# A change to a kernel

A Trainium2 kernel in Tile. Each change is traced through the code before it is run; then its result is given, and at the end why.

## The inputs

From the reference program:

~~~python
D_MODEL = 1024
BATCH = 1
SEQ = 256
DEPTH = 2
HEAD_DIM = 64
GDN_WIDTH = 3 * D_MODEL // 8
CONV_WIDTH = D_MODEL // 4
FOX_WIDTH = D_MODEL - GDN_WIDTH - CONV_WIDTH
MIX_WIDTH = GDN_WIDTH + CONV_WIDTH + FOX_WIDTH
GDN_HEADS = GDN_WIDTH // HEAD_DIM
FOX_HEADS = FOX_WIDTH // HEAD_DIM
GDN_SHORT_CONV = 4
GDN_CHUNK = 64
CONV_KERNEL = 31
FOX_BLOCK = 128
FFN_DENSE = ((8 * D_MODEL // 3 + 127) // 128) * 128
N_EXPERTS = 8
TOP_K = 2
FFN_EXPERT = 7 * D_MODEL // 2
MOE_BLOCK = 128
N_DENSE = (DEPTH + 1) // 2
N_MOE = DEPTH // 2
DEEPNORM_ALPHA = (2 * DEPTH) ** 0.25
DEEPNORM_BETA = (8 * DEPTH) ** -0.25
LN_EPS = 1e-5
NORM_EPS = 1e-6
IN_SIZES = (GDN_WIDTH, GDN_WIDTH, GDN_WIDTH, GDN_HEADS, GDN_HEADS, GDN_WIDTH,
            2 * CONV_WIDTH,
            FOX_WIDTH, FOX_WIDTH, FOX_WIDTH, FOX_HEADS)
IN_COLS = sum(IN_SIZES)
kernel_name = 'hybrid_gdn_conformer_fox_moe_deepnorm'
~~~

The reference program's inputs, by name, type and shape:

~~~text
x: float32 [1, 256, 1024]
w_in: float32 [2, 1024, 3218]
mix_scale: float32 [2, 1024]
w_out: float32 [2, 1024, 1024]
gdn_conv_w: float32 [2, 4, 1152]
gdn_a_log: float32 [2, 6]
gdn_dt_bias: float32 [2, 6]
gdn_norm_w: float32 [2, 64]
cnv_dw_w: float32 [2, 31, 256]
cnv_dw_b: float32 [2, 256]
cnv_ln_g: float32 [2, 256]
cnv_ln_b: float32 [2, 256]
fox_f_bias: float32 [2, 6]
ln_mix_g: float32 [2, 1024]
ln_mix_b: float32 [2, 1024]
ln_ffn_g: float32 [2, 1024]
ln_ffn_b: float32 [2, 1024]
ffn_w1: float32 [1, 1024, 2816]
ffn_w3: float32 [1, 1024, 2816]
ffn_w2: float32 [1, 2816, 1024]
moe_router: float32 [1, 1024, 8]
moe_w1: float32 [1, 8, 1024, 3584]
moe_w3: float32 [1, 8, 1024, 3584]
moe_w2: float32 [1, 8, 3584, 1024]
~~~

## The kernel

This version passes the check below. Parts that the changes do not touch are left out, as marked.

~~~python
from contextlib import ExitStack, nullcontext
import concourse.bass as bass
import concourse.tile as tile
from concourse import mybir
from concourse._compat import with_exitstack
F32 = mybir.dt.float32
F32R = mybir.dt.float32r
I32 = mybir.dt.int32
AF = mybir.ActivationFunctionType
OP = mybir.AluOpType
AX = mybir.AxisListType
PSUM = bass.MemoryType.PSUM
D = 1024
SEQ = 256
NB = 2
HD = 64
H = 6
# ... lines 18 to 23 stand in the diff
ORDER = 'TQVGFKkRCab'
TURNS = [None] + [0] * 21
FFN_DENSE = 2816
FFN_EXPERT = 3584
NE = 8
ALPHA = 4.0 ** 0.25
LN_EPS = 1e-5
NORM_EPS = 1e-6
BIG = 1.0e30
C_Q, C_K, C_V, C_DEC, C_GATE, C_GLU = 0, 384, 768, 1152, 1164, 1548
C_FQ, C_FK, C_FV = 2060, 2444, 2828
R_C4, R_C31, R_CB, R_LG, R_LB, R_MS, R_NW, R_ROWS = 0, 36, 98, 100, 102, 104, 112, 113
@with_exitstack
def tile_hybrid_decoder(ctx: ExitStack, tc: tile.TileContext, x_in, w_in, mix_scale, w_out, gdn_conv_w,
                        gdn_a_log, gdn_dt_bias, gdn_norm_w, cnv_dw_w, cnv_dw_b, cnv_ln_g, cnv_ln_b,
                        fox_f_bias, ln_mix_g, ln_mix_b, ln_ffn_g, ln_ffn_b, ffn_w1, ffn_w3, ffn_w2,
                        moe_router, moe_w1, moe_w3, moe_w2, out, stop=None):
# ... lines 41 to 46 stand in the diff
    def more_weights(name):
        stack = ctx.enter_context(ExitStack())
        wp["more"] = stack.enter_context(tc.tile_pool(name=name, bufs=1, side="right", reuse_waits="tile"))
        wp["stack"] = stack
# ... lines 51 to 78 stand in the diff
    V.tensor_scalar(id64, jp, 0.0, None, op0=OP.is_equal)
    V.tensor_scalar(msk_dt, up64, 2.0 * BIG, -BIG, op0=OP.mult, op1=OP.add)
    ci = tmp.tile([128, 64], I32, name="ci")
    ri = tmp.tile([128, 64], I32, name="ri")
    G.iota(ci, pattern=[[1, 64]], base=0, channel_multiplier=0)
    G.iota(ri, pattern=[[0, 64]], base=0, channel_multiplier=1)
    V.tensor_scalar(ri, ri, 63, None, op0=OP.bitwise_and)
    V.tensor_tensor(ri, ri, ci, op=OP.bitwise_xor)
    xr = tmp.tile([128, 64], F32, name="xr")
    V.tensor_copy(xr, ri)
    xlo_ = tmp.tile([128, 64], F32, name="xlo_")
    V.tensor_scalar(xlo_, jp, 0.0, None, op0=OP.is_lt)
# ... lines 91 to 106 stand in the diff
    mhalf = cst.tile([128, 16], F32, name="mhalf")
    V.memset(mhalf, -0.5)
    xt = cst.tile([128, NB, D], F32, name="xt")
    for b in range(NB):
# ... lines 111 to 123 stand in the diff
                        bass.AP(tensor=t.tensor, offset=t.offset + l * H, ap=[[0, 128], [1, H]]))
        q.dma_start(rows[R_C31:R_CB], cnv_dw_w[l].rearrange("k (i c) -> (k i) c", c=128))
        q.dma_start(rows[R_CB:R_LG], cnv_dw_b[l].rearrange("(i c) -> i c", c=128))
        q.dma_start(rows[R_LG:R_LB], cnv_ln_g[l].rearrange("(i c) -> i c", c=128))
        q.dma_start(rows[R_LB:R_MS], cnv_ln_b[l].rearrange("(i c) -> i c", c=128))
        q.dma_start(rows[R_MS:R_NW], mix_scale[l].rearrange("(i c) -> i c", c=128))
        for s in range(2):
            q.dma_start(rows[R_NW:R_ROWS, 64 * s:64 * s + 64], gdn_norm_w[l].rearrange("(o c) -> o c", o=1))
        return rows
    def turn_params(l, rows, p):
        T.transpose(p[:, :R_ROWS], rows, ident[:R_ROWS, :R_ROWS])
        V.tensor_copy(par[l][:, :R_ROWS], p[:, :R_ROWS])
        V.tensor_scalar(par[l][:, R_MS:R_MS + 3], par[l][:, R_MS:R_MS + 3], par[l][:, R_NW:R_NW + 1], None,
                        op0=OP.mult)
        V.tensor_scalar(par[l][:, R_C31:R_CB], par[l][:, R_C31:R_CB], 0.5, None, op0=OP.mult)
        S.activation(small[l][:, 0:6], small[l][:, 0:6], AF.Exp)
        V.tensor_scalar(small[l][:, 0:6], small[l][:, 0:6], -1.0, None, op0=OP.mult)
    def bcast_row(dst, src_row):
        nc.gpsimd.dma_start(dst, bass.AP(tensor=src_row.tensor, offset=src_row.offset, ap=[[0, 128], [1, D]]))
    rows_ = [load_params(0, nc.scalar), None]
# ... lines 144 to 160 stand in the diff
            T.matmul(o, a[0], b[0], start=first and i == 0, stop=False)
            if wide:
                T.matmul(o, a[1], b[0], start=False, stop=False)
            else:
                T.matmul(o, a[0], b[1], start=False, stop=False)
        for i, (a, b) in enumerate(terms):
            if wide:
                T.matmul(o, a[0], b[1], start=False, stop=last and i == n - 1)
            else:
                T.matmul(o, a[1], b[0], start=False, stop=last and i == n - 1)
    def rsqrt_small(dst, src, n, eps, scale, pool):
        V.tensor_scalar(dst, src, scale, eps, op0=OP.mult, op1=OP.add)
        G.tensor_tensor(dst, dst, mhalf[:, :n], op=OP.pow)
    xhl = [cst.tile([128, 8, SEQ], F32R, name=n) for n in ("xth", "xtl")]
    def transpose_x(b, mk):
        for g in range(2):
            p = mk()
            for j in range(4):
                k = 4 * g + j
                T.transpose(p[:, j * 128:(j + 1) * 128], xt[:, b, k * 128:(k + 1) * 128], ident)
            pv = p.rearrange("p (j t) -> p j t", j=4)
            hi = xhl[0][:, 4 * g:4 * g + 4, b * 128:(b + 1) * 128]
            lo = xhl[1][:, 4 * g:4 * g + 4, b * 128:(b + 1) * 128]
            S.activation(hi, pv, AF.Copy)
            V.tensor_sub(lo, pv, hi.bitcast(F32))
    def layer_norm_block(b, y, gam, bet, lp):
        xb = xt[:, b, :]
        r = lp.tile([128, D], F32, name="lnr", tag="lnr", bufs=2) if y else xb
        for h, yy in enumerate(y or ()):
            V.scalar_tensor_tensor(r[:, 512 * h:512 * h + 512], xb[:, 512 * h:512 * h + 512], ALPHA, yy,
                                   op0=OP.mult, op1=OP.add)
        st = lp.tile([128, 2, 6], F32, name="lnst", tag="lnst", bufs=2)
        for h in range(2):
            V.bn_stats(st[:, h, :], r[:, 512 * h:512 * h + 512])
        mv = lp.tile([128, 2], F32, name="lnmv", tag="lnmv", bufs=2)
        V.bn_aggr(mv, st)
        rs = lp.tile([128, 1], F32, name="lnrs", tag="lnrs", bufs=2)
        rsqrt_small(rs, mv[:, 1:2], 1, LN_EPS, 1.0, lp)
        V.scalar_tensor_tensor(r, r, mv[:, 0:1], gam, op0=OP.subtract, op1=OP.mult)
        V.scalar_tensor_tensor(xb, r, rs, bet, op0=OP.mult, op1=OP.add)
    def store_x(src):
        for b in range(NB):
            nc.sync.dma_start(out[0, b * 128:(b + 1) * 128, :], src[:, b, :])
    def mixer(l):
        W = w_in[l].rearrange("(j p) c -> p j c", p=128)
        P = par[l]
        if wp["more"]:
            fewer_weights()
        with ExitStack() as es:
            mp = es.enter_context(tc.tile_pool(name=f"mixed{l}", bufs=1, reuse_waits="tile"))
            ps = es.enter_context(tc.tile_pool(name=f"mps{l}", bufs=1, space=PSUM, reuse_waits="tile"))
            inner = es.enter_context(ExitStack())
            gp = inner.enter_context(tc.tile_pool(name=f"mix{l}", bufs=1, reuse_waits="tile"))
# ... lines 214 to 223 left out
            mix = [mp.tile([128, 8, SEQ], F32R, name=n, tag=n) for n in ("mxh", "mxl")]
            def put_mixed(i, t, src, f):
                hi, lo = mix[0][:, i, t], mix[1][:, i, t]
                S.activation(hi, src, AF.Copy, scale=f)
                V.scalar_tensor_tensor(lo, src, f, hi.bitcast(F32), op0=OP.mult, op1=OP.subtract)
            turns = []
            def in_turn():
                k = turns.pop(0) if turns else None
                return nullcontext() if k is None else tc.issue_after(chain[min(k, len(chain) - 1)])
            def proj_tiles(c0, n, use):
                i = 0
                while i < n:
                    k = min(2, n - i)
                    w = load(W[:, :, c0 + 128 * i:c0 + 128 * (i + k)], 8, 128 * k)
                    for a in range(k):
                        p = pj()
                        with in_turn():
                            mm3(p[:, :SEQ], [((w[0][:, j, a * 128:a * 128 + 128], w[1][:, j, a * 128:a * 128 + 128]),
                                              (xhl[0][:, j, :], xhl[1][:, j, :])) for j in range(8)],
                                True, True, False)
                        use(i + a, p[:, :SEQ])
                    i += k
            def proj_tok(c0, n, use):
                w = load(W[:, :, c0:c0 + n], 8, n)
                for b in range(NB):
                    p = pj()
                    t = slice(b * 128, b * 128 + 128)
                    with in_turn():
                        mm3(p[:, :n], [((xhl[0][:, j, t], xhl[1][:, j, t]), (w[0][:, j, :], w[1][:, j, :]))
# ... lines 253 to 255 left out
            gs = gp.tile([128, NB, GW], F32, name="gs")
            def use_dz(b, p):
                V.tensor_copy(dz[:, b, :], p[:, 0:12])
                S.activation(gs[:, b, 0:244], p[:, 12:256], AF.Silu)
            proj_tok(C_DEC, 256, use_dz)
            sm = small[l]
            def softplus(dst, z, n):
                e = gp.tile([128, NB, 6], F32, name="spe", tag="spe", bufs=2)
                V.scalar_tensor_tensor(e, z, -1.0, z, op0=OP.mult, op1=OP.min)
                S.activation(e, e, AF.Exp)
                S.activation(e, e, AF.Ln, bias=1.0)
                V.scalar_tensor_tensor(dst, z, 0.0, e, op0=OP.max, op1=OP.add)
            gg = gp.tile([128, NB, H], F32, name="gg")
            V.tensor_add(dz[:, :, 0:6], dz[:, :, 0:6], sm[:, None, 6:12].to_broadcast([128, NB, H]))
            softplus(gg, dz[:, :, 0:6], 6)
            V.tensor_mul(gg, gg, sm[:, None, 0:6].to_broadcast([128, NB, H]))
            bet = gp.tile([128, NB, H], F32, name="bet")
            S.activation(bet, dz[:, :, 6:12], AF.Exp, scale=-1.0)
# ... lines 274 to 277 left out
            for b in range(NB):
                T.matmul(pg[:, 12 * b:12 * b + 6], ubd, gg[:, b, :], start=True, stop=True)
                T.matmul(pg[:, 12 * b + 6:12 * b + 12], bd, gg[:, b, :], start=True, stop=True)
            V.tensor_copy(gcs.rearrange("p b k h -> p (b k h)"), pg[:, :24])
            egc = gp.tile([128, NB, H], F32, name="egc")
            S.activation(egc, gcs[:, :, 0, :], AF.Exp)
            egd = gp.tile([128, NB, H], F32, name="egd")
            V.tensor_sub(egd, gcs[:, :, 1, :], gcs[:, :, 0, :])
            S.activation(egd, egd, AF.Exp)
            egl = gp.tile([128, 4, 3], F32, name="egl")
            pg = g1()
            for b in range(NB):
                for p in range(2):
                    for hp in range(2):
                        T.matmul(pg[64 * hp:64 * hp + 64, 3 * (2 * b + p):3 * (2 * b + p) + 3],
                                 bd[:, 64 * p:64 * p + 64], gg[:, b, hp::2], start=True, stop=True)
            S.activation(egl.rearrange("p c i -> p (c i)"), pg[:, :12], AF.Exp)
            DT = []
            for b in range(NB):
                r = gp.tile([128, H, 64], F32, name="drow", tag="sc", bufs=4)
                G.tensor_mul(r, up64[:, None, :].to_broadcast([128, H, 64]),
                             gg[:, b, :, None].to_broadcast([128, H, 64]))
                p = g1()
                T.matmul(p[:, :384], bd, r.rearrange("p h c -> p (h c)"), start=True, stop=True)
                d = gp.tile([128, H, 64], F32, name="dt", tag="dt", bufs=2)
                V.tensor_sub(d, p[:, :384].rearrange("p (h c) -> p h c", h=H),
                             gcs[:, b, 0, :, None].to_broadcast([128, H, 64]))
                V.tensor_tensor(d, d, msk_dt[:, None, :].to_broadcast([128, H, 64]), op=OP.min)
                S.activation(d, d, AF.Exp)
                DT.append(d)
            def short_conv(g, keep):
                def use(i, p):
                    ch = 3 * g + i
                    cv = gp.tile([128, SEQ], F32, name="cv", tag="cv", bufs=6)
                    c = R_C4 + 27 + ch
                    S.activation(cv, p, AF.Copy, scale=P[:, c:c + 1])
# ... lines 314 to 357 left out
            for b in range(NB):
# ... lines 359 to 362 left out
                kn = scaled(kt[b], rk[b], "kn", "sc", 4)
# ... lines 364 to 372 left out
            def in_chunk(b, left, name):
                p = g1(), g1()
                for h in range(H):
                    hp, i = h % 2, h // 2
                    hs = slice(64 * hp, 64 * hp + 64)
# ... lines 378 to 497 left out
            def fox_heads(tiles):
                for i in tiles:
# ... lines 500 to 505 left out
                    for hp in range(2):
                        h = 2 * i + hp
                        hs = slice(64 * hp, 64 * hp + 64)
# ... lines 509 to 526 left out
                        pt = f1()
# ... lines 528 to 541 left out
            def recurrence():
# ... lines 543 to 562 left out
                for b in range(NB):
# ... lines 564 to 566 left out
                    for c in range(2):
# ... lines 568 to 571 left out
                        else:
                            pve, pvo = g1(), g1()
                            for h in range(H):
                                hp, i = h % 2, h // 2
                                hs = slice(64 * hp, 64 * hp + 64)
# ... lines 577 to 582 left out
                            for h in range(H):
                                hp, i = h % 2, h // 2
                                hs = slice(64 * hp, 64 * hp + 64)
# ... lines 586 to 590 left out
                        if n < 3:
# ... lines 592 to 600 left out
                            else:
                                V.tensor_mul(sn, ST, egl[:, n, :, None].to_broadcast([128, 3, 64]))
# ... lines 603 to 611 left out
                    OA.append(o)
            steps = dict(R=recurrence, Q=queries, V=values, G=glu, C=long_conv, F=fox_values, K=lambda: fox_qk(0, 2),
# ... lines 614 to 617 left out
            for b in range(NB):
                sq = gp.tile([128, H, HD], F32, name="osq", tag="sc", bufs=4)
                S.activation(sq, OA[b], AF.Square)
# ... lines 621 to 624 left out
                V.tensor_mul(og, OA[b], gs[:, b, :].rearrange("p (h d) -> p h d", h=H))
# ... lines 626 to 628 left out
                for i in range(3):
                    T.transpose(p[:, 128 * i:128 * i + 128], ov[:, 128 * i:128 * i + 128], ident)
                    put_mixed(i, slice(128 * b, 128 * b + 128), p[:, 128 * i:128 * i + 128],
                              P[:, R_MS + i:R_MS + 1 + i])
            for b in range(NB):
                p = f1()
                for i in range(2):
                    T.transpose(p[:, 128 * i:128 * i + 128], ca[:, i, b * 128:b * 128 + 128], ident)
                st = gp.tile([128, 6], F32, name="cst", tag="cst", bufs=2)
# ... lines 638 to 645 left out
                for i in range(2):
                    T.transpose(p[:, 128 * i:128 * i + 128], cn[:, 128 * i:128 * i + 128], ident)
                m = gp.tile([128, 2, 128], F32, name="mb", tag="mb", bufs=2)
                for i in range(2):
                    S.activation(m[:, i, :], p[:, 128 * i:128 * i + 128], AF.Silu,
                                 bias=P[:, R_LB + i:R_LB + i + 1], scale=P[:, R_LG + i:R_LG + i + 1])
                    put_mixed(3 + i, slice(128 * b, 128 * b + 128), m[:, i, :], P[:, R_MS + 3 + i:R_MS + 4 + i])
            inner.close()
            more_weights(f"more{l}")
            gp = es.enter_context(tc.tile_pool(name=f"ln{l}", bufs=1, reuse_waits="tile"))
            gam = gp.tile([128, D], F32, name="gam")
            bta = gp.tile([128, D], F32, name="bta")
            bcast_row(gam, ln_mix_g[l])
            bcast_row(bta, ln_mix_b[l])
            WO = w_out[l].rearrange("(k p) d -> p k d", p=128)
            py = [[pj(), pj()], [g1(), g1()]]
            wo = [load(WO[:, 2 * k:2 * k + 2, :], 2, D, ("base", "more")[k // 2]) for k in range(4)]
            for b in range(NB):
                t = slice(b * 128, b * 128 + 128)
                for k, (hi, lo) in enumerate(wo):
                    for hf in range(2):
                        cc = slice(512 * hf, 512 * hf + 512)
                        mm3(py[b][hf], [((mix[0][:, 2 * k + q, t], mix[1][:, 2 * k + q, t]),
                                         (hi[:, q, cc], lo[:, q, cc])) for q in range(2)], k == 0, k == 3, True)
                layer_norm_block(b, py[b], gam, bta, gp)
# ... lines 671 to 674 left out
    xh, xl = [t.rearrange("p a b -> p (a b)").rearrange("p (b d) -> p b d", b=NB) for t in xhl]
    logits = cst.tile([128, NB, NE], F32, name="logits")
    def route(b, mk, lp):
        xT = lp.tile([128, 8, 128], F32, name="xT", tag="xT", bufs=2)
        for g in range(2):
            p = mk()
            for j in range(4):
                k = 4 * g + j
                T.transpose(p[:, 128 * j:128 * j + 128], xt[:, b, 128 * k:128 * k + 128], ident)
            pv = p.rearrange("p (j t) -> p j t", j=4)
            if g == 0:
                S.activation(xT[:, 0:4, :], pv, AF.Copy)
# ... lines 687 to 689 left out
        for j in range(8):
            T.matmul(p[:, :NE], xT[:, j, :], rt[:, j, :], start=(j == 0), stop=(j == 7))
        V.tensor_copy(logits[:, b, :], p[:, :NE])
        split(xt[:, b, :], xh[:, b, :], xl[:, b, :])
    def dense_ffn(l):
        li = l // 2
        W1 = ffn_w1[li].rearrange("(j p) f -> p j f", p=128)
        W3 = ffn_w3[li].rearrange("(j p) f -> p j f", p=128)
        W2 = ffn_w2[li].rearrange("(k p) d -> p k d", p=128)
        with ExitStack() as es:
            gp = es.enter_context(tc.tile_pool(name="ffn", bufs=1, reuse_waits="tile"))
            ps = es.enter_context(tc.tile_pool(name="fps", bufs=1, space=PSUM, reuse_waits="tile"))
            gam = gp.tile([128, D], F32, name="gam")
            bta = gp.tile([128, D], F32, name="bta")
            bcast_row(gam, ln_ffn_g[l])
            bcast_row(bta, ln_ffn_b[l])
            py = [[ps.tile([128, 512], F32, name="py", tag="py", bufs=4) for hf in range(2)] for b in range(NB)]
            nf = FFN_DENSE // 128
            def down(w2, hs, g, bs=range(NB)):
                for b in bs:
                    t = slice(b * 128, b * 128 + 128)
                    for hf in range(2):
                        cc = slice(512 * hf, 512 * hf + 512)
                        mm3(py[b][hf], [((hh[:, t], hl[:, t]), (w2[0][:, a, cc], w2[1][:, a, cc]))
                                        for a, (hh, hl) in enumerate(hs)], g == 0, g == nf // 2 - 1, True)
            pend = None
            for g in range(nf // 2):
                w1 = load(W1[:, :, 256 * g:256 * g + 256], 8, 256)
                w3 = load(W3[:, :, 256 * g:256 * g + 256], 8, 256)
                hs = []
                for a in range(2):
                    ph = ps.tile([128, 2, SEQ], F32, name="ph", tag="ph", bufs=4)
                    for m, w in ((0, w1), (1, w3)):
                        mm3(ph[:, m, :], [((w[0][:, j, a * 128:a * 128 + 128], w[1][:, j, a * 128:a * 128 + 128]),
                                           (xhl[0][:, j, :], xhl[1][:, j, :])) for j in range(8)], True, True, False)
                    h = gp.tile([128, SEQ], F32, name="h", tag="h", bufs=3)
                    S.activation(h, ph[:, 0, :], AF.Silu)
                    V.tensor_mul(h, h, ph[:, 1, :])
                    hh = gp.tile([128, SEQ], F32R, name="hh", tag="hh", bufs=5)
                    hl = gp.tile([128, SEQ], F32R, name="hl", tag="hl", bufs=5)
                    split(h, hh, hl)
                    hs.append((hh, hl))
                if pend and g < nf // 2 - 1:
                    down(*pend)
                    pend = None
                w2 = load(W2[:, 2 * g:2 * g + 2, :], 2, D)
                last, pend = pend, (w2, hs, g)
            for b in range(NB):
                for pd in (last, pend):
                    down(*pd, [b])
                layer_norm_block(b, py[b], gam, bta, gp)
                transpose_x(b, lambda: ps.tile([128, 512], F32, name="pxT", tag="ph", bufs=4))
    def moe(l):
        li = l // 2
        with ExitStack() as es:
            gp = es.enter_context(tc.tile_pool(name="moe", bufs=1, reuse_waits="tile"))
            ps = es.enter_context(tc.tile_pool(name="eps", bufs=1, space=PSUM, reuse_waits="tile"))
            def t1():
                return ps.tile([128, 512], F32, name="t1", tag="t1", bufs=2)
            def t2():
                return ps.tile([128, 512], F32, name="ph", tag="ph", bufs=2)
            gam = gp.tile([128, D], F32, name="gam")
            bta = gp.tile([128, D], F32, name="bta")
            bcast_row(gam, ln_ffn_g[l])
            bcast_row(bta, ln_ffn_b[l])
            sel = gp.tile([128, NB, NE], F32, name="sel")
            gate = gp.tile([128, NB, NE], F32, name="gate")
            later = gp.tile([128, NE, NE], F32, name="later")
            G.iota(later, pattern=[[1, NE], [-1, NE]], base=0, channel_multiplier=0,
                   allow_small_or_imprecise_dtypes=True)
            V.tensor_scalar(later, later, 0.0, None, op0=OP.is_gt)
            e_idx = gp.tile([128, NE], F32, name="e_idx")
            G.iota(e_idx, pattern=[[1, NE]], base=0, channel_multiplier=0, allow_small_or_imprecise_dtypes=True)
            sq = [128, NE, NE]
            def ranks(dst, v, n):
                sh = [128, n, NE, NE]
                other = v[:, :, None, :].to_broadcast(sh)
                own = v[:, :, :, None].to_broadcast(sh)
# ... lines 768 to 771 left out
                V.tensor_mul(eq, eq, later[:, None].to_broadcast(sh))
                V.tensor_add(gt, gt, eq)
                V.tensor_reduce(dst, gt, axis=AX.X, op=OP.add)
            rank = gp.tile([128, NB, NE], F32, name="rank")
            ranks(rank, logits, NB)
            V.tensor_scalar(sel, rank, 2.0, None, op0=OP.is_lt)
            p = t1()
            T.matmul(p[:, 0:NE], supper, sel[:, 0, :], start=True, stop=True)
            T.matmul(p[:, NE:2 * NE], ones, sel[:, 0, :], start=True, stop=False)
            T.matmul(p[:, NE:2 * NE], supper, sel[:, 1, :], start=False, stop=True)
            T.matmul(p[:, 2 * NE:3 * NE], ones, sel[:, 0, :], start=True, stop=False)
            T.matmul(p[:, 2 * NE:3 * NE], ones, sel[:, 1, :], start=False, stop=True)
            pos = gp.tile([128, NB, NE], F32, name="pos")
            V.scalar_tensor_tensor(pos, p[:, :2 * NE].rearrange("p (b e) -> p b e", b=NB), 1.0, sel,
                                   op0=OP.add, op1=OP.mult)
            V.tensor_scalar(pos, pos, -1.0, None, op0=OP.add)
            cnt = gp.tile([128, NE], F32, name="cnt")
            V.tensor_copy(cnt, p[:, 2 * NE:3 * NE])
            slots = gp.tile([128, SEQ], F32, name="slots")
            G.iota(slots, pattern=[[1, SEQ]], base=0, channel_multiplier=0, allow_small_or_imprecise_dtypes=True)
            posj = gp.tile([128, NB, NE], F32, name="posj")
            gatej = gp.tile([128, NB, NE], F32, name="gatej")
            def gather(k, g, pos=posj):
                oh = gp.tile([128, NB, 128], F32R, name="oh", tag="oh", bufs=2)
                for b in range(NB):
                    V.tensor_scalar(oh[:, b, :], slots[:, 128 * g:128 * g + 128], pos[:, b, k:k + 1], None,
                                    op0=OP.is_equal)
                pt = t1()
                for b in range(NB):
# ... lines 801 to 809 stand in the diff
                            kk = 4 * q + j
# ... lines 811 to 819 stand in the diff
                    cc = slice(512 * hf, 512 * hf + 512)
                    yh = gp.tile([128, 512], F32R, name="yh", tag="yh", bufs=2)
                    yl = gp.tile([128, 512], F32R, name="yl", tag="yl", bufs=2)
                    split(gr["y"][hf], yh, yl)
                    for b in range(NB):
                        p = t1()
                        T.matmul(p, gr["ohT"][:, b, :], yh, start=True, stop=False)
                        T.matmul(p, gr["ohT"][:, b, :], yl, start=False, stop=True)
                        V.scalar_tensor_tensor(xt[:, b, cc], p, gatej[:, b, k:k + 1], xt[:, b, cc],
                                               op0=OP.mult, op1=OP.add)
# ... lines 830 to 888 stand in the diff
            V.tensor_sub(gate, logits, mx[:, :, 0:1].to_broadcast([128, NB, NE]))
            S.activation(gate, gate, AF.Exp)
            V.tensor_mul(gate, gate, sel)
            V.tensor_reduce(mx[:, :, 1:2], gate, axis=AX.X, op=OP.add)
            V.reciprocal(mx[:, :, 1:2], mx[:, :, 1:2])
            V.tensor_mul(gate, gate, mx[:, :, 1:2].to_broadcast([128, NB, NE]))
            for b in range(NB):
                S.activation(xt[:, b, :], xt[:, b, :], AF.Copy, scale=ALPHA)
            key = gp.tile([128, 1, NE], F32, name="key")
            V.tensor_copy(key[:, 0, :], cnt)
            V.memset(key[:, :, 0:1], 1.0e6)
            erank = gp.tile([128, 1, NE], F32, name="erank")
            ranks(erank, key, 1)
            job = gp.tile(sq, F32, name="job")
            V.tensor_tensor(job, erank.to_broadcast(sq), e_idx[:, :, None].to_broadcast(sq),
                            op=OP.is_equal)
            by = gp.tile(sq, F32, name="by")
            def by_job(dst, v):
                V.tensor_mul(by, job, v[:, None, :].to_broadcast(sq))
                V.tensor_reduce(dst, by, axis=AX.X, op=OP.add)
            order = gp.tile([128, 2 * NE + 1], F32, name="order")
            by_job(order[:, 0:NE], e_idx)
            for b in range(NB):
                by_job(posj[:, b, :], pos[:, b, :])
                by_job(gatej[:, b, :], gate[:, b, :])
            by_job(order[:, NE:2 * NE], cnt)
            V.tensor_tensor(order[:, 2 * NE:], order[:, NE:NE + 1], order[:, NE + 2:NE + 3], op=OP.max)
            V.tensor_tensor(order[:, 2 * NE:], order[:, 2 * NE:], order[:, NE + 3:NE + 4], op=OP.max)
            order_i = gp.tile([128, 2 * NE + 1], I32, name="order_i")
# ... lines 918 to 930 stand in the diff
    mixer(0)
    if stop == "mix0":
        return store_x(xt)
    rows_[1] = load_params(1, nc.gpsimd)
    dense_ffn(0)
    if stop == "ffn0":
        return store_x(xt)
# ... lines 938 to 943 stand in the diff
        'cnv_dw_b', 'cnv_ln_g', 'cnv_ln_b', 'fox_f_bias', 'ln_mix_g', 'ln_mix_b', 'ln_ffn_g', 'ln_ffn_b',
        'ffn_w1', 'ffn_w3', 'ffn_w2', 'moe_router', 'moe_w1', 'moe_w3', 'moe_w2']
_OUTS = [((1, 256, 1024), 'float32')]
def kernel(**inputs):
    import numpy as _np
    import concourse.bacc as _bacc
    import concourse.tile as _tile
    from concourse import mybir as _mybir
    from concourse.bass_utils import run_bass_kernel_spmd as _run
    nc = _bacc.Bacc("TRN2", target_bir_lowering=False, num_devices=1)
    arrays, args = {}, []
    for name in _INS:
        a = _np.ascontiguousarray(inputs[name])
        arrays[f"in_{name}_dram"] = a
        args.append(nc.dram_tensor(f"in_{name}_dram", a.shape, _mybir.dt.from_np(a.dtype), kind="ExternalInput").ap())
    for i, (shape, dtype) in enumerate(_OUTS):
        dt = _mybir.dt.from_np(_np.dtype(dtype))
        args.append(nc.dram_tensor(f"out_{i}_dram", shape, dt, kind="ExternalOutput").ap())
    with _tile.TileContext(nc, schedule_with_timeline_sim=True) as tc:
        tile_hybrid_decoder(tc, *args)
    r = _run(nc, [arrays], core_ids=[0])
    return r.results[0]["out_0_dram"]
~~~

## The check

Each version is built for the chip and then run in the instruction-level simulator with its race detector on. The run must end, and the outputs must be finite and agree with the reference within bounds. A version can fail by a data race, a semaphore race, a deadlock, NaN or inf, wrong values, a read of memory that it has not written, or a refusal by the build. The simulator fills memory that was never written with NaN and refuses most reads of bytes that still belong to an earlier tile. Tile gives a tile its slot at its first write; tiles of one tag take their slots in the order in which the code first writes them, while other ready work may be reordered; a deadlock over slots is found when the kernel is built.

## Change 1, to the kernel above

~~~diff
--- before.py
+++ after.py
@@ -18,6 +18,7 @@
 GW = 384
 CW = 256
 CK = 31
+HB = 3
 POOL_TAPS = 8
 PB = dict(pj=2, g1=3, f1=3)
 PL, PO = 'pj', 'g1'
@@ -41,6 +42,8 @@
     nc = tc.nc
     V, S, G, T = nc.vector, nc.scalar, nc.gpsimd, nc.tensor
     cst = ctx.enter_context(tc.tile_pool(name="cst", bufs=1))
+    mixers = ctx.enter_context(ExitStack())
+    mcst = mixers.enter_context(tc.tile_pool(name="mcst", bufs=1, reuse_waits="tile"))
     wp = {"more": None, "n": 0,
           "base": ctx.enter_context(tc.tile_pool(name="wgt", bufs=1, side="right", reuse_waits="tile"))}
     WB = (3, 2, 2)
@@ -51,28 +54,28 @@
     def fewer_weights():
         wp["stack"].close()
         wp["more"] = None
-    iot = cst.tile([128, 128], F32, name="iot")
+    iot = mcst.tile([128, 128], F32, name="iot")
     G.iota(iot, pattern=[[1, 128]], base=0, channel_multiplier=-1, allow_small_or_imprecise_dtypes=True)
     ident = cst.tile([128, 128], F32, name="ident")
     V.tensor_scalar(ident, iot, 0.0, None, op0=OP.is_equal)
-    upper = cst.tile([128, 128], F32, name="upper")
+    upper = mcst.tile([128, 128], F32, name="upper")
     V.tensor_scalar(upper, iot, 0.0, None, op0=OP.is_ge)
     supper = cst.tile([128, 128], F32, name="supper")
     V.tensor_scalar(supper, iot, 0.0, None, op0=OP.is_gt)
     ones = cst.tile([128, 128], F32, name="ones")
     V.memset(ones, 1.0)
-    bd = cst.tile([128, 128], F32, name="bd")
+    bd = mcst.tile([128, 128], F32, name="bd")
     V.memset(bd, 0.0)
     V.memset(bd[:64, :64], 1.0)
     V.memset(bd[64:, 64:], 1.0)
-    ubd = cst.tile([128, 128], F32, name="ubd")
+    ubd = mcst.tile([128, 128], F32, name="ubd")
     V.tensor_mul(ubd, upper, bd)
     tmp_stack = ctx.enter_context(ExitStack())
     tmp = tmp_stack.enter_context(tc.tile_pool(name="tmp", bufs=1, side="right"))
     jp = tmp.tile([128, 64], F32, name="jp")
-    up64 = cst.tile([128, 64], F32, name="up64")
-    id64 = cst.tile([128, 64], F32, name="id64")
-    msk_dt = cst.tile([128, 64], F32, name="msk_dt")
+    up64 = mcst.tile([128, 64], F32, name="up64")
+    id64 = mcst.tile([128, 64], F32, name="id64")
+    msk_dt = mcst.tile([128, 64], F32, name="msk_dt")
     for p in range(2):
         V.tensor_copy(jp[64 * p:64 * p + 64], iot[64 * p:64 * p + 64, 64 * p:64 * p + 64])
     V.tensor_scalar(up64, jp, 0.0, None, op0=OP.is_ge)
@@ -91,16 +94,16 @@
     V.tensor_mul(xlo_, xlo_, xr)
     lvl = []
     for k in range(6):
-        m = cst.tile([128, 64], F32, name=f"lvl{k}")
+        m = mcst.tile([128, 64], F32, name=f"lvl{k}")
         V.tensor_scalar(m, xlo_, float(2 ** (k + 1)), None, op0=OP.is_lt)
         V.scalar_tensor_tensor(m, xlo_, float(2 ** k), m, op0=OP.is_ge, op1=OP.mult)
         lvl.append(m)
-    lvl0t = cst.tile([128, 64], F32, name="lvl0t")
+    lvl0t = mcst.tile([128, 64], F32, name="lvl0t")
     V.tensor_scalar(lvl0t, jp, 0.0, None, op0=OP.is_gt)
     V.tensor_mul(lvl0t, lvl0t, xr)
     V.tensor_scalar(lvl0t, lvl0t, 1.0, None, op0=OP.is_equal)
     tmp_stack.close()
-    fmask = cst.tile([128, 384], F32, name="fmask")
+    fmask = mcst.tile([128, 384], F32, name="fmask")
     V.tensor_scalar(fmask[:, 0:128], iot, 0.0, BIG, op0=OP.is_gt, op1=OP.mult)
     V.memset(fmask[:, 128:256], 0.0)
     V.tensor_copy(fmask[:, 256:384], fmask[:, 0:128])
@@ -111,13 +114,13 @@
         nc.sync.dma_start(xt[:, b, :], x_in[0, b * 128:(b + 1) * 128, :])
     par, small = [], []
     for l in range(2):
-        pt = cst.tile([128, 128], F32, name=f"par{l}")
-        sm = cst.tile([128, 18], F32, name=f"small{l}")
+        pt = mcst.tile([128, 128], F32, name=f"par{l}")
+        sm = mcst.tile([128, 18], F32, name=f"small{l}")
         par.append(pt)
         small.append(sm)
     rt = cst.tile([128, 8, NE], F32, name="rt")
     def load_params(l, q):
-        rows = cst.tile([R_ROWS, 128], F32, name="rows", tag="rows", bufs=1)
+        rows = mcst.tile([R_ROWS, 128], F32, name="rows", tag="rows", bufs=1)
         q.dma_start(rows[R_C4:R_C31], gdn_conv_w[l].rearrange("k (i c) -> (k i) c", c=128))
         for i, t in enumerate((gdn_a_log, gdn_dt_bias, fox_f_bias)):
             q.dma_start(small[l][:, 6 * i:6 * i + 6],
@@ -144,17 +147,24 @@
     def split(src, hi, lo):
         S.activation(hi, src, AF.Copy)
         V.tensor_sub(lo, src, hi.bitcast(F32))
-    def load(src, a, b, which=None):
+    def stage(src, a, b, which=None):
         if which is None:
             which = ("base", "more")[wp["n"] % 2] if wp["more"] else "base"
             wp["n"] += 1
-        t = []
-        for name, n, dt in zip(("w", "whi", "wlo"), WB, (F32, F32R, F32R)):
-            x = wp[which].tile([128, 2048], dt, name=name, tag=name, bufs=n)
-            t.append(x[:, :a * b].rearrange("p (a b) -> p a b", a=a))
-        nc.sync.dma_start(t[0], src)
-        split(*t)
-        return t[1:]
+        t = wp[which].tile([128, 2048], F32, name="w", tag="w", bufs=WB[0])
+        t = t[:, :a * b].rearrange("p (a b) -> p a b", a=a)
+        nc.sync.dma_start(t, src)
+        return which, t
+    def parts(staged):
+        which, w = staged
+        r = []
+        for name, n in (("whi", WB[1]), ("wlo", WB[2])):
+            t = wp[which].tile([128, 2048], F32R, name=name, tag=name, bufs=n)
+            r.append(t[:, :w.shape[1] * w.shape[2]].rearrange("p (a b) -> p a b", a=w.shape[1]))
+        split(w, *r)
+        return r
+    def load(*args):
+        return parts(stage(*args))
     def mm3(o, terms, first, last, wide):
         n = len(terms)
         for i, (a, b) in enumerate(terms):
@@ -801,9 +811,8 @@
                     T.transpose(pt[:, 128 * b:128 * b + 128], oh[:, b, :].bitcast(F32), ident)
                 ohT = gp.tile([128, NB, 128], F32R, name="ohT", tag="ohT", bufs=3)
                 V.tensor_copy(ohT, pt[:, :256].rearrange("p (b t) -> p b t", b=NB))
-                xg = []
-                for src, nm in ((xh, "xgh"), (xl, "xgl")):
-                    d = gp.tile([128, 8, 128], F32R, name=nm, tag=nm, bufs=3)
+                xg = gp.tile([128, 8, 2, 128], F32R, name="xg", tag="xg", bufs=3)
+                for i, src in enumerate((xh, xl)):
                     for q in range(2):
                         p = t1()
                         for j in range(4):
@@ -811,9 +820,34 @@
                             for b in range(NB):
                                 T.matmul(p[:, 128 * j:128 * j + 128], src[:, b, 128 * kk:128 * kk + 128],
                                          oh[:, b, :], start=(b == 0), stop=(b == NB - 1))
-                        S.activation(d[:, 4 * q:4 * q + 4, :], p.rearrange("p (j t) -> p j t", j=4), AF.Copy)
-                    xg.append(d)
-                return {"k": k, "x": xg, "ohT": ohT}
+                        S.activation(xg[:, 4 * q:4 * q + 4, i, :], p.rearrange("p (j t) -> p j t", j=4), AF.Copy)
+                return {"k": k, "x": xg, "oh": oh, "ohT": ohT, "packed": False}
+            def pack(gr):
+                oh = gp.tile([128, NB, 2, 64], F32, name="oh2")
+                V.tensor_copy(oh, gr["oh"][:, :, None, 0:64].bitcast(F32).to_broadcast([128, NB, 2, 64]))
+                x = gp.tile([128, 8, 2, 64], F32R, name="xp")
+                V.tensor_copy(x, gr["x"][:, :, :, 0:64])
+                pt = t1()
+                for b in range(NB):
+                    T.transpose(pt[:, 128 * b:128 * b + 128], oh[:, b].rearrange("p s t -> p (s t)"), ident)
+                ohT = gp.tile([128, NB, 128], F32R, name="ohT", tag="ohT", bufs=3)
+                V.tensor_copy(ohT, pt[:, :256].rearrange("p (b t) -> p b t", b=NB))
+                return dict(gr, x=x, ohT=ohT, packed=True)
+            def flat(a):
+                return a.rearrange("p s t -> p (s t)")
+            def mm_packed(o, terms, first, last):
+                n = len(terms)
+                for i, (a, b) in enumerate(terms[:-1]):
+                    T.matmul(o, flat(a), b[0], start=first and i == 0, stop=False)
+                for a, b in terms:
+                    T.matmul(o[:64], a[:, 0, :], b[1], start=False, stop=False)
+                a, b = terms[-1]
+                T.matmul(o, flat(a), b[0], start=first and n == 1, stop=last)
+            def sum_parts(p, name):
+                t = gp.tile([64, 256], F32, name=name, tag=name, bufs=1)
+                S.activation(t, p[64:], AF.Copy)
+                V.tensor_add(t, t, p[:64])
+                return t
             def scatter(gr):
                 k = gr["k"]
                 for hf in range(2):
@@ -830,59 +864,93 @@
             def rows(w, e):
                 w = w[li, e:e + 1] if isinstance(e, int) else w[li, bass.ds(e, 1)]
                 return w.rearrange("o (j p) f -> p (o j) f", p=128)
-            def first(gs, W, f0):
+            def first(gs, W, f0, get):
                 n = 512 // len(gs)
                 p = t2()
                 k = 8 // (3 - len(gs))
                 for j in range(0, 8, k):
-                    hi, lo = load(W[:, j:j + k, f0:f0 + n], k, n)
+                    hi, lo = get(W[:, j:j + k, f0:f0 + n], k, n)
                     for i, gr in enumerate(gs):
-                        mm3(p[:, n * i:n * i + n], [((gr["x"][0][:, j + q, :], gr["x"][1][:, j + q, :]),
-                                                     (hi[:, q, :], lo[:, q, :])) for q in range(k)],
-                            j == 0, j + k == 8, True)
+                        o, x = p[:, n * i:n * i + n], gr["x"]
+                        if gr["packed"]:
+                            mm_packed(o, [(x[:, j + q], (hi[:, q, :], lo[:, q, :])) for q in range(k)],
+                                      j == 0, j + k == 8)
+                        else:
+                            mm3(o, [((x[:, j + q, 0, :], x[:, j + q, 1, :]), (hi[:, q, :], lo[:, q, :]))
+                                    for q in range(k)], j == 0, j + k == 8, True)
                 return p
-            def second(gs, hT, W2, k0, start, stop):
+            def second(gs, hT, W2, k0, start, stop, get):
                 nt = 4 // len(gs)
                 if start:
                     for gr in gs:
                         gr["y"] = [ps.tile([128, 512], F32, name="py", tag="py", bufs=4) for hf in range(2)]
                 for q in range(0, nt, 2):
-                    hi, lo = load(W2[:, k0 + q:k0 + q + 2, :], 2, D)
-                    for i, gr in enumerate(gs):
-                        ts = [slice((i * nt + q + k) * 128, (i * nt + q + k) * 128 + 128) for k in range(2)]
+                    hi, lo = get(W2[:, k0 + q:k0 + q + 2, :], 2, D)
+                    for gr, ht in zip(gs, hT):
                         for hf in range(2):
                             cc = slice(512 * hf, 512 * hf + 512)
-                            mm3(gr["y"][hf], [((hT[0][:, t], hT[1][:, t]), (hi[:, k, cc], lo[:, k, cc]))
-                                              for k, t in enumerate(ts)], start and q == 0, stop and q + 2 == nt, True)
+                            w = [(hi[:, k, cc], lo[:, k, cc]) for k in range(2)]
+                            if gr["packed"]:
+                                mm_packed(gr["y"][hf], [(ht[:, q + k], w[k]) for k in range(2)],
+                                          start and q == 0, stop and q + 2 == nt)
+                            else:
+                                mm3(gr["y"][hf], [((ht[:, 0, q + k, :], ht[:, 1, q + k, :]), w[k]) for k in range(2)],
+                                    start and q == 0, stop and q + 2 == nt, True)
                 if stop:
                     for gr in gs:
                         scatter(gr)
-            def run(jobs, groups=None):
-                pend = nxt = None
-                groups = groups or [gather(jobs[0][1], g) for g in jobs[0][2]]
-                for i, (e, k, gs) in enumerate(jobs):
-                    W1, W3, W2 = rows(moe_w1, e), rows(moe_w3, e), rows(moe_w2, e)
-                    n = 512 // len(gs)
-                    nf = FFN_EXPERT // n
-                    for f in range(nf):
-                        p1 = first(groups, W1, n * f)
-                        p3 = first(groups, W3, n * f)
+            def expert(e, groups, pend, get, ahead=None):
+                W1, W3, W2 = rows(moe_w1, e), rows(moe_w3, e), rows(moe_w2, e)
+                n = 512 // len(groups)
+                m = n // 128
+                nf = FFN_EXPERT // n
+                made = None
+                for f in range(nf):
+                    p1 = first(groups, W1, n * f, get)
+                    p3 = first(groups, W3, n * f, get)
+                    hs = []
+                    for i, gr in enumerate(groups):
+                        a, b, w = p1[:, n * i:n * i + n], p3[:, n * i:n * i + n], 128
+                        if gr["packed"]:
+                            a, b, w = sum_parts(a, "pa"), sum_parts(b, "pb"), 64
                         h = gp.tile([128, 512], F32, name="h", tag="h", bufs=2)
-                        S.activation(h, p1, AF.Silu)
-                        V.tensor_mul(h, h, p3)
-                        if pend:
-                            second(*pend)
+                        h = h[:w, :n]
+                        S.activation(h, a, AF.Silu)
+                        V.tensor_mul(h, h, b)
+                        hs.append(h)
+                    if pend:
+                        second(*pend)
+                    hT = []
+                    ht = gp.tile([128, 1024], F32R, name="hT", tag="hT", bufs=2)
+                    for i, (gr, h) in enumerate(zip(groups, hs)):
+                        w = h.shape[0]
                         pt = t1()
-                        for q in range(4):
-                            T.transpose(pt[:, 128 * q:128 * q + 128], h[:, 128 * q:128 * q + 128], ident)
-                        hh = gp.tile([128, 512], F32R, name="hh", tag="hh", bufs=2)
-                        hl = gp.tile([128, 512], F32R, name="hl", tag="hl", bufs=2)
-                        split(pt, hh, hl)
-                        pend = (groups, (hh, hl), W2, n // 128 * f, f == 0, f == nf - 1)
-                        if f == nf - 3 and i + 1 < len(jobs):
-                            nxt = [gather(jobs[i + 1][1], g) for g in jobs[i + 1][2]]
-                    groups = nxt
-                second(*pend)
+                        for q in range(m):
+                            T.transpose(pt[:, w * q:w * q + w], h[:, 128 * q:128 * q + 128], ident[:w, :w])
+                        t = ht[:, 512 * i:512 * i + 2 * w * m]
+                        src = pt[:, :w * m].rearrange("p (q t) -> p q t", q=m)
+                        if gr["packed"]:
+                            t = t.rearrange("p (q s t) -> p q s t", q=m, s=2)
+                            split(src, t[:, :, 0, :], t[:, :, 1, :])
+                        else:
+                            t = t.rearrange("p (s q t) -> p s q t", q=m, s=2)
+                            split(src, t[:, 0], t[:, 1])
+                        hT.append(t)
+                    pend = (groups, hT, W2, m * f, f == 0, f == nf - 1, get)
+                    if f == nf - 3 and ahead:
+                        made = ahead()
+                return pend, made
+            def run(ks, g, groups=None, ahead=None):
+                pend, nxt = None, groups or [gather(ks[0], g)]
+                for k, kn in zip(ks, ks[1:] + [None]):
+                    pend, nxt = expert(experts[k], nxt, pend, load,
+                                       ahead if kn is None else lambda: [gather(kn, g)])
+                return pend, nxt
+            def whole_job(groups, ready):
+                ready = list(ready)
+                def get(*src):
+                    return ready.pop(0) if ready else load(*src, "more")
+                second(*expert(experts[1], groups, None, get)[0])
             first_job = gather(0, 0, pos)
             mx = gp.tile([128, NB, 2], F32, name="mx")
             V.tensor_reduce(mx[:, :, 0:1], logits, axis=AX.X, op=OP.max)
@@ -918,13 +986,23 @@
             V.tensor_copy(order_i, order)
             over = nc.values_load(order_i[0:1, 2 * NE:2 * NE + 1], min_val=0, max_val=SEQ,
                                   skip_runtime_bounds_check_because="a count of 256 tokens")
+            many = nc.values_load(order_i[0:1, NE + 1:NE + 2], min_val=0, max_val=SEQ,
+                                  skip_runtime_bounds_check_because="a count of 256 tokens")
             experts = [0] + [nc.values_load(order_i[0:1, k:k + 1], engines=[mybir.EngineType.SP], min_val=0,
                                             max_val=NE - 1,
                                             skip_runtime_bounds_check_because="a rank of 8 experts")
                              for k in range(1, NE)]
-            run([(experts[k], k, [0, 1] if k == 1 else [0]) for k in range(NE)], [first_job])
+            pend, big = run([k for k in range(NE) if k != 1], 0, [first_job], lambda: [gather(1, 0), gather(1, 1)])
+            second(*pend)
+            W1, W3 = [rows(w, experts[1]) for w in (moe_w1, moe_w3)]
+            ready = [stage(w, 8, 256, "base") for w in (W1[:, :, 0:256], W3[:, :, 0:256])]
+            ready = [parts(t) for t in ready]
+            with tc.If(many < 193) as few:
+                whole_job([big[0], pack(big[1])], ready)
+            with few.Else():
+                whole_job(big, ready)
             with tc.If(over > 128):
-                run([(experts[k], k, [1]) for k in (0, 2, 3)])
+                second(*run([0, 2, 3], 1)[0])
             for b in range(NB):
                 layer_norm_block(b, None, gam, bta, gp)
     nc.gpsimd.dma_start(rt, moe_router[0].rearrange("(j p) e -> p j e", p=128))
@@ -938,6 +1016,7 @@
     mixer(1)
     if stop == "mix1":
         return store_x(xt)
+    mixers.close()
     moe(1)
     store_x(xt)
 _INS = ['x', 'w_in', 'mix_scale', 'w_out', 'gdn_conv_w', 'gdn_a_log', 'gdn_dt_bias', 'gdn_norm_w', 'cnv_dw_w',
~~~

### Trace

1. Hunks in order.
 - `HB = 3` adds a name.
 - A pool `mcst` opens after `cst`. iot, upper, bd, ubd, up64, id64, msk_dt, lvl*, lvl0t, fmask, par*, small* and rows move into it.
 - `load` becomes `stage` (DMA into tag w) and `parts` (whi and wlo).
 - `gather` makes one `xg [128,8,2,128]` with 3 bufs and also returns `oh`.
 - `pack`, `flat`, `mm_packed` and `sum_parts` are new, with tags oh2, xp, pa and pb.
 - `first` and `second` take `get`, with a packed branch. `run` splits into `expert`, `run` and `whole_job`, with hT replacing hh and hl.
 - The driver loads `many`, runs job 1 last under If/Else, then runs the overflow jobs. `mixers.close()` precedes `moe(1)`.

2. Does anything in moe read an `mcst` tile after `mixers.close()`? The printed moe and route code reads `ident`, `supper`, `ones`, `rt`, `xt`, `xhl`, `logits` and `mhalf`. All stay in `cst`. `slots`, `later` and `e_idx` are its own. `par`, `small` and `rows` serve the mixers, and `rows_[1]` is filled before `mixer(1)`. Lines 687-689 and 768-771 are left out, and nothing printed suggests a mask there. The name question closes on what is printed.

3. `cst` still gains tiles (xhl, logits) after `mcst` opens above it. Is that order legal? The mixer opens `mixed`, then `mix`, and then calls `mp.tile` for mxh and mxl. Addresses are symbolic until scheduling, so late growth of a lower pool is supported. On the left side `mcst` is the top pool when closed: the mixer's own ExitStack has ended, while `wgt` and `more1` are on the right. Moe tiles that reuse its bytes depend on the old accessors through Tile's releases.

4. Space. hT is 2×4 KiB, against hh+hl at 4×2 KiB. xg is 3×8 KiB, against 6×4 KiB. New are xp 4 KiB, oh2 2 KiB (2·2·64·4 is 1024 bytes, so 1 KiB is the right figure), and pa and pb 1 KiB each. Growth is 7 KiB. The freed pool: iot, upper, bd and ubd 2 KiB; up64, id64 and msk_dt 0.75; seven level masks 1.75; fmask 1.5; par 1; rows 0.5; small about 0.14. That is over 7.5 KiB, so moe does not grow.

5. `stage`/`parts`. For `load` the same tags, counts and shapes follow, w before whi and wlo. `ready` stages two base w tiles (3 slots) and then takes both base whi and both base wlo slots, held into the If. Could `whole_job` need a third base slot? `return ready.pop(0) if ready else load(*src, "more")` sends every later load to the other pool, and `mixer(1)` left `more1` open. No wait on a held slot arises.
 The pops match: at f=0 `first(groups, W1, ...)` with two groups has k=8//1=8, one trip at `W[:, 0:8, 0:256]`; W3 is next. `ready = list(ready)` copies, so Else gets both again.

6. Loop by hand, one group: n=512, m=4, nf=7; `first` has k=4, loads [4,512]=2048. `second` has nt=4, q=0,2; k0=4f, last 24, touching rows 24-27 of 28. hT: 2·128·4=1024 columns, viewed (s q t).
 Two groups: n=256, m=2, nf=14; k0=2f, last 26, rows 26-27. Unpacked t uses 512 columns from 0 or 512. Packed uses 2·64·2=256 columns from 512. The unwritten rest of ht is never indexed, since `hT` holds only the views.

7. Packed arithmetic. `flat(x[:, j])` gives 128 stationary columns: 64 hi, 64 lo. The output has hi·whi in rows 0-63 and lo·whi in rows 64-127; `T.matmul(o[:64], a[:, 0, :], b[1]...)` adds hi·wlo to the first half. Same three terms as `mm3`.
 Start bits: for n=8 the first flat matmul starts, seven run, then eight 64-row ones onto set bits, then the last flat stops. For n=2 one flat starts, likewise. Every row is written by a start before being added to.

8. Two groups share bank p in `first`. Does group 1's start wipe group 0's sum? The Trainium skill's PSUM page says a start clears bits over the whole bank but not data. With k=8 there is one j trip, so group 0 has already issued its final matmul, and TensorE writes land in issue order. Its data survives. The y tiles are separate banks.

9. `sum_parts`: ScalarE reads PSUM partitions 64-127 into SBUF 0-63, then VectorE adds one SBUF and one PSUM input. Only one PSUM input is taken, as the PSUM page requires. The two engines read different quadrants of the bank, and the add depends on t anyway. h becomes [64,256]; the transpose uses `ident[:w, :w]` and gives [128,64]; `split` writes F32R hi and lo at s=0,1. `flat(ht[:, q + k])` is contiguous over s and t.

10. `pack`: oh columns 0-63 are doubled to (s t)=128 and transposed, so ohT row s·64+t selects slot t for both halves. `scatter` therefore adds the hi row and the lo row for each token. Is 64 slots enough? `many` is order column NE+1, job 1's count; `many < 193` leaves at most 192-128=64 in group 1. A count at or below 128 gives zero columns, hence zeros. At 193 and above, Else runs the full form.

11. Slots. At expert job 7, f=4, `ahead` gathers two: oh takes 2 of 2, xg holds job 7 plus two, 3 of 3. The prior expert's xg had its last read in its own `first` calls, and its ohT was released by the scatter called at this expert's f=0. ohT is 3 of 3. `pack`'s fourth ohT needs job 7's, released by `second(*pend)` placed before the If. py: job 7's two banks are scattered before the four of `whole_job` are written. PSUM totals t1 2, ph 2, py 4: eight banks.
 h has 2 slots: two groups take both, and the transposes free them before the next f. hT: the older tile is read by `second(*pend)` before a third is written. pa and pb have one slot each, read into h before the next f.

12. Closures and control. `lambda: [gather(kn, g)]` is called inside the same `expert` call, so kn is current. The last k takes `ahead`; in the overflow run it is None. `big` is what that call made. pend carries seven items, matching `second`. `gr["y"]` is reset at start in each branch. Job order changes only the order of sums into xt; posj, gatej and experts are still indexed by k. All jobs 0-7 run once in group 0, job 1 in both groups, and 0, 2, 3 in group 1 under `over`, whose maximum covers those columns.
 `many` is loaded as `over` is, for every engine. If followed directly by Else is the documented form.

13. New operands. tensor_copy of a bitcast, broadcast oh writes F32 for the F32 transpose. xp is F32R copied from F32R. Moving operands stay F32R. The 4-D copies have at most three free dims. No GpSimd access to PSUM is added.

14. Weighing: no printed line fails. The riskiest new access is `o[:64]` accumulating into part of a bank that another group shares, closed by the k=8 single trip and by the start on the full 128 rows. Residual risk lies in the branch-local tiles under Else and in the left-out lines. The forecast is that the version should pass.

Verdict before the run: it passes the check (chance of passing: 85 in 100).

### Result

The version passed the check.

## Why change 1 passed

A near version deadlocked:

~~~text
DeadlockException: Deadlock detected!
Tile xg_17511 (needed by I-17502, BassTileConditionalBlock from kernel.py::1004) is waiting for a slot of tag 'xg' (without tag= or offset=, a tile's tag is its name) of pool 'moe' (bufs=3); only 1 of that tag's slots is held (by gb_13213), but this control-flow block can't start until as many are free as its body uses.
If the tiles on a line above must be live at the same time, raise bufs= for their tag or give some of them another tag.
  line 1040, in kernel: with _tile.TileContext(nc, schedule_with_timeline_sim=True) as tc:
~~~

From that version to this one (the hunks that bear on the fault; 8 others are left out):

~~~diff
--- before.py
+++ after.py
@@ -758,4 +759,8 @@
             def t2():
                 return ps.tile([128, 512], F32, name="ph", tag="ph", bufs=2)
+            gam = gp.tile([128, D], F32, name="gam")
+            bta = gp.tile([128, D], F32, name="bta")
+            bcast_row(gam, ln_ffn_g[l])
+            bcast_row(bta, ln_ffn_b[l])
             sel = gp.tile([128, NB, NE], F32, name="sel")
             gate = gp.tile([128, NB, NE], F32, name="gate")
@@ -993,9 +996,6 @@
             second(*pend)
             W1, W3 = [rows(w, experts[1]) for w in (moe_w1, moe_w3)]
-            ready = [stage(w, 8, 256, "base") for w in (W1[:, :, 0:256], W3[:, :, 0:256], W1[:, :, 256:512])]
-            ready[:2] = [parts(t) for t in ready[:2]]
-            gb = gp.tile([128, 2, D], F32, name="gb", tag="xg", bufs=3)
-            bcast_row(gb[:, 0, :], ln_ffn_g[l])
-            bcast_row(gb[:, 1, :], ln_ffn_b[l])
+            ready = [stage(w, 8, 256, "base") for w in (W1[:, :, 0:256], W3[:, :, 0:256])]
+            ready = [parts(t) for t in ready]
             with tc.If(many < 193) as few:
                 whole_job([big[0], pack(big[1])], ready)
@@ -1005,5 +1005,5 @@
                 second(*run([0, 2, 3], 1)[0])
             for b in range(NB):
-                layer_norm_block(b, None, gb[:, 0, :], gb[:, 1, :], gp)
+                layer_norm_block(b, None, gam, bta, gp)
     nc.gpsimd.dma_start(rt, moe_router[0].rearrange("(j p) e -> p j e", p=128))
     mixer(0)
~~~

The most breakable place is the slot count at the second control-flow block. `with tc.If(over > 128)` runs `run([0, 2, 3], 1)`, and each of its three `gather` calls writes one `xg` tile, whose tag has `bufs=3`. By the message's rule, a block cannot start until as many slots of a tag are free as its body uses. So all three must be free there.

They are. The earlier experts' `xg` tiles and `big`'s two are last read inside `whole_job`'s branches or before them, and nothing after the block reads that tag. The final `layer_norm_block(b, None, gam, bta, gp)` reads `gam` and `bta`, tiles of their own tags, allocated at the start of `moe`.

The near version instead wrote `gb = gp.tile([128, 2, D], F32, name="gb", tag="xg", bufs=3)` before the branches and read it in the layer norm after the overflow block. One `xg` slot was therefore held across that block, leaving two for three gathers. The message names exactly that: `xg`, one slot held by `gb_13213`. The block is the `over > 128` one by the printed position. The build refused that program, so nothing reached a chip. `mcst` and `mixers.close()` plausibly give back the space for separate rows; no run shows that.

The trace in hindsight. Step 11 did the deciding kind of count: at job 7 the `xg` tag is at 3 of 3, and `pack`'s fourth `ohT` gets job 7's slot in time. It stopped short of the overflow block, where `run([0, 2, 3], 1)` needs all three `xg` slots at entry. Step 12 walked that block only for its jobs and `ahead`. Step 14 named `o[:64]` as the riskiest access, while the near version broke on a slot held over a block.

Step 2 rests partly on left-out lines, step 3 on a view of pool growth and release, and step 12 on an unprinted default for the engines of `values_load`. The pass settles these doubts, and the slots of the Else branch's tiles, for the build; for the simulator it settles them only on the branches that the run took, which are not printed.

To carry over. When a change adds or moves tiles around a Tile control-flow block, count for each tag the tiles its body uses against the slots held by other tiles that are read after the block.
